# A change to a kernel

A Trainium2 kernel in raw Bass. Each change is traced through the code before it is run; then its result is given, and at the end why.

## The inputs

From the reference program:

~~~python
D_MODEL = 1024
BATCH = 1
SEQ = 256
DEPTH = 2
N_A_LAYERS = DEPTH // 2
N_B_LAYERS = DEPTH - N_A_LAYERS
D_FF = 2816
CONV_WIDTH = 3
N_HEADS = 16
N_KV_GROUPS = 4
HEADS_PER_GROUP = N_HEADS // N_KV_GROUPS
HEAD_DIM = D_MODEL // N_HEADS
N_BRANCH = 3
CMP_BLOCK = 32
CMP_STRIDE = 16
CMP_HIDDEN = 2 * HEAD_DIM
SLC_BLOCK = 64
N_SELECT = 16
WINDOW = 512
Q_BLOCK = 128
N_BUCKETS = 32
MAX_EXACT = N_BUCKETS // 2
MAX_DISTANCE = 4096
EPS = 1e-6
NEG = -1e30
BIG = 1e30
QBLK = 128
NORM_EPS = 1e-6
ROPE_BASE = 10000.0
MAX_POS_OFFSET = 4096
A_HEADS = 8
A_HEAD_DIM = 64
IDX_HEADS = 4
IDX_DIM = 64
DSA_TOPK = 256
A_WIDTH = A_HEADS * A_HEAD_DIM
B_HEADS = 4
B_QK_DIM = 64
B_V_DIM = 128
RET_CHUNK = 128
B_WIDTH = B_HEADS * B_V_DIM
C_HEADS = 4
C_QK_DIM = 64
C_V_DIM = 128
C_WIDTH = C_HEADS * C_V_DIM
D_HEADS = 8
D_NOPE_DIM = 64
D_ROPE_DIM = 32
D_V_DIM = 64
D_Q_LORA = 256
D_KV_LORA = 128
D_WIDTH = D_HEADS * D_V_DIM
EVEN_MIX_WIDTH = A_WIDTH + B_WIDTH
EVEN_IN = sum(EVEN_WIDTHS)
def setup_inputs(seed=0):
    out = dict(first_inputs(seed))
    for name, value in second_inputs(seed + 1).items():
        if name != "x":
            out[name + "_2"] = value
    return out
def setup_inputs(seed=0):
    import zlib
    import numpy as np
    out = dict(_drawn_inputs(seed))
    spreads = {}
    factors = {'ffn2_norm': 3.116,
     'attn_q_norm': 7.746,
     'kv_norm': 5.181,
     'k_norm': 7.448,
     'cmp_pe_k': 4.583,
     'post_norm_2': 3.446,
     'diff_subln_2': 6.727,
     'mla_q_norm_2': 8.0,
     'mla_kv_norm_2': 8.0}
    for name, (base, spread) in spreads.items():
        noise = np.random.default_rng([zlib.crc32(name.encode()), seed]).standard_normal(out[name].shape)
        drawn = base * np.exp(spread * noise) if base else spread * noise
        out[name] = __import__('jax').numpy.asarray(drawn.astype(out[name].dtype))
    for name, factor in factors.items():
        out[name] = (out[name] * factor).astype(out[name].dtype)
    return out
~~~

## The kernel

This version passes the check below. Parts that the changes do not touch are left out, as marked.

~~~python
from contextlib import ExitStack
import numpy as np
import concourse.bass as bass
from concourse import mybir
F32 = mybir.dt.float32
F32R = mybir.dt.float32r
BF16 = mybir.dt.bfloat16
I32 = mybir.dt.int32
ALU = mybir.AluOpType
ACT = mybir.ActivationFunctionType
AX = mybir.AxisListType.X
P = 128
T = 256
D = 1024
KT = D // P
FF = 2816
FC = FF // P
# ... lines 18 to 24 left out
NC = 15
LAM_INIT = 0.8 - 0.6 * float(np.exp(-0.3))
SQRT_D = 0.125
PI_A, PI_B = 6.28125, 1.93500518798828125e-3
# ... lines 29 to 35 stand in the diff
BW = 383
G_FFN1_0, G_FFN1_1, G_MIX_0, G_MIX_1, G_FFN2_0, G_FFN2_1, G_PRE_0, G_PRE_1, G_POST_0, G_POST_1, G_KV = range(11)
def shape_constants():
    c = np.zeros((P, C_W), np.float32)
    i = np.arange(P)
    c[:, C_ID:C_ID + P] = np.eye(P)
    c[:, C_BLK:C_BLK + P] = (i[:, None] // 64 == i[None, :] // 64)
    c[:, C_ONE:C_ONE + P] = 1.0
    for m in range(P):
        lo = m % 64 < 32
        c[m + 32 if lo else m - 32, C_PB + m] = -1.0 if lo else 1.0
    for m in range(64, 96):
        lo = m < 80
        c[m + 16 if lo else m - 16, C_PD + m] = -1.0 if lo else 1.0
    k = np.arange(T)
    c[:, C_M:C_M + T] = np.where(k[None, :] <= P + i[:, None], 0.0, NEG)
    c[:, C_M + T:C_M + 384] = np.where(i[None, :] <= i[:, None], 0.0, NEG)
    for h in range(4):
# ... lines 54 to 56 left out
        c[:, C_DEC + 384 * h:C_DEC + 384 * h + T] = dec
        c[:, C_DEC + 384 * h + T:C_DEC + 384 * (h + 1)] = dec[:, :P]
# ... lines 59 to 74 left out
def build(nc, a, out):
    ctx = ExitStack()
    with ctx:
# ... lines 78 to 80 left out
        def S(name):
            if name not in sems:
                sems[name] = ctx.enter_context(nc.semaphore(name))
            return sems[name]
# ... lines 85 to 90 left out
        cst = sb("cst", [P, C_W])
# ... lines 92 to 94 left out
        onehot = sb("onehot", [33, 2 * EW])
        rb = sb("rb", [33, 16])
        vecs = arena[:, 11].rearrange("p (a b) -> p a b", a=2)
        par = sb("par", [P, 160])
# ... lines 99 to 107 left out
        posi = arena[:, 10].bitcast(I32)
        angles, turn = (arena[:, 8], arena[:, 12]), arena[:, 9]
        rope = sb("rope", [P, 4, T])
        eps = sb("eps", [P, 1])
        lut = sb("lut", [P, 1])
# ... lines 113 to 120 left out
        rln = sb("rln", [P, T])
# ... lines 122 to 132 left out
        bank = [ctx.enter_context(nc.psum_tensor(f"bank{i}", [P, 512], F32)) for i in range(8)]
# ... lines 134 to 148 left out
        frow = t384[:, :, :, :].rearrange("p a b c -> p (a b c)")
# ... lines 150 to 170 left out
        MIX = {"nsa": [qT[:, i] for i in range(8)],
# ... lines 172 to 175 left out
        w1s = (pbuf[:, :, :].rearrange("p a c -> p (a c)")[:, 0:16 * P].rearrange("p (j c) -> p j c", c=P),
# ... lines 177 to 240 left out
        PARAMS = []
        row = 0
        for w, n in (("ffn1_norm", 16), ("mix_norm", 16), ("ffn2_norm", 16), ("pre_norm_2", 16), ("post_norm_2", 16)):
            PARAMS.append((vecs[row:row + n, 0, :], a[w].rearrange("a (t p) -> (a t) p", p=P)))
            row += n
        PARAMS.append((vecs[80:88, 0, :], a["kv_norm"].rearrange("(t p) -> t p", p=P)))
        PARAMS.append((vecs[88:112, 0, :], a["conv_w"][0].rearrange("w (t p) -> (w t) p", p=P)))
        PARAMS.append((vecs[112:113, 0, :], a["diff_subln_2"]))
        PARAMS.append((vecs[113:115, 0, :], a["mla_q_norm_2"][0].rearrange("(t p) -> t p", p=P)))
        PARAMS.append((vecs[115:116, 0, :], a["mla_kv_norm_2"]))
        for half in range(2):
            c = slice(64 * half, 64 * half + 64)
            PARAMS.append((vecs[116:117, 0, c], a["attn_q_norm"]))
            PARAMS.append((vecs[117:120, 0, c], a["k_norm"]))
            PARAMS.append((w2k[:, c], a["cmp_w2_k"]))
# ... lines 256 to 262 stand in the diff
            wa, wb = Ring("a"), Ring("b")
            def load_in(f, i, u):
                wa.wait_free(sp, i, u)
                s = wa.slot(u)
                for g in range(2):
                    sp.dma_start(raw_a[:, s, :, g * P:(g + 1) * P], ffn_in[f][:, :, g, bass.ds(i * T + u * P, P)]
                                 ).then_inc(wa.loaded[s], 16)
# ... lines 270 to 285 stand in the diff
                wb.advance(FC)
            def load_conv():
                def load(i, u):
                    load_groups(i, u, 0, (0, 1))
                    sp.wait_ge(S("b_lo"), wb.n + u + 1 + 2 * i)
                    s = wb.slot(u)
                    sp.dma_start(raw_b[:, s], conv_out[:, bass.ds(i * 2 + u, 1), :].rearrange("p a c -> p (a c)")
                                 ).then_inc(wb.loaded[s], 16)
                    load_groups(i, u, 1, (2,))
                def load_groups(i, u, j, groups):
                    wa.wait_free(sp, 2 * i, 2 * u + j)
                    s = wa.slot(j)
                    for k, g in enumerate(groups):
                        sp.dma_start(raw_a[:, s, :, k * P:(k + 1) * P],
                                     conv_in[:, :, g, bass.ds(i * T + u * P, P)]).then_inc(wa.loaded[s], 16)
                chunks(sp, KT, load)
# ... lines 302 to 306 left out
            def load_a(dst, src):
                wa.wait_free(sp)
                s = wa.slot()
                sp.dma_start(dst(s), src).then_inc(wa.loaded[s], 16)
                wa.advance()
            def load_rows(w):
                v = kmaj(w)
                for c in range(KT):
                    sp.wait_ge(S("b_lo"), wb.n + 1)
                    s = wb.slot()
                    sp.dma_start(raw_b[:, s], v[:, c, :]).then_inc(wb.loaded[s], 16)
                    wb.advance()
            for tt in range(2):
                sp.dma_start(xn[:, tt, :], a["x"][0, tt * P:(tt + 1) * P, :]).then_inc(S("x_loaded"), 16)
# ... lines 321 to 330 stand in the diff
            load_cols(q_w, Q_COLS)
            load_ffn_first(3)
            load_rows(a["attn_w_o"][0])
            load_ffn(3)
            load_cols(even_w, EVEN_COLS)
            sp.wait_ge(S("rot_ready"), 1)
            sp.dma_start(uq, kmaj(a["mla_w_uq_2"][0])).then_inc(S("latent_w_loaded"), 16)
            sp.dma_start(ukv, a["mla_w_ukv_2"][0]).then_inc(S("latent_w_loaded"), 16)
# ... lines 339 to 341 left out
            for j in range(4):
                half, tt = j // 2, j % 2
                c = slice(half * 512, (half + 1) * 512)
                sp.wait_ge(S("y_copied"), j + 1)
                sp.dma_start(out[0, tt * P:(tt + 1) * P, c], xn[:, tt, c]).then_inc(S("y_stored"), 16)
            sp.wait_ge(S("y_stored"), 64)
            sp.wait_ge(S("bias_stored"), 128)
        def fm(chunk, dst, func=ACT.Copy):
            return (chunk, [("F", 0, lambda w: w[:, 0:P], P), ("F", T, lambda w: w[:, P:T], P)],
                    lambda act, b: act.activation(dst.rearrange("p t c -> p (t c)"), b[:, :], func))
        def nat(chunk, col, n, dst, func=ACT.Copy):
            return (chunk, [("N", T * tt, lambda w: w[:, col:col + n], tt) for tt in range(2)],
                    lambda act, b: act.activation(dst, b[:, :].rearrange("p (t c) -> p t c", t=2)[:, :, 0:n], func))
# ... lines 355 to 385 left out
        def nsa_units():
            units = []
            for pair in range(8):
                maps = []
                for h in (2 * pair, 2 * pair + 1):
# ... lines 391 to 397 left out
                    for br in range(2):
                        src = kT if (g % 2) * 64 == half else kS
# ... lines 400 to 446 left out
        def _(pe):
            wb = Ring("b")
            n = dict(rn=0, sq=0, sqn=0, pj=0, ffn=0, hid=0, sa=0, ps=0, res=4)
            mm = nc.tensor.matmul
            pe.sem_inc(wb.free, 2)
            def sum_squares(nacc, w, mat, src=None):
                src = sqs[:, :] if src is None else src
                n["sq"] += 1
                pe.wait_ge(S("sq_ready"), n["sq"])
                pe.wait_ge(S("rt_ready"), n["rn"])
# ... lines 457 to 461 left out
            def sum_residual():
                pe.wait_ge(S("rt_ready"), n["rn"])
# ... lines 464 to 473 left out
            def sum_pairs():
                n["ps"] += 2
                pe.wait_ge(S("pairs_ready"), n["ps"])
                pe.wait_ge(S("rt_ready"), n["rn"])
# ... lines 478 to 485 left out
            def mm3(dst, wh, wl, xh, xl, start, stop):
                mm(dst, wh, xh, start=start, stop=False)
                mm(dst, wh, xl, start=False, stop=False)
                return mm(dst, wl, xh, start=False, stop=stop)
            def open_bank(b):
                mm(bank[b][:, :], zero[:, 0:P], zero[:, :], start=True, stop=False)
            def close_bank(b):
                return mm(bank[b][:, :], zero[:, 0:P], zero[:, :], start=False, stop=True)
            def open_acc():
                for b in range(4):
                    mm(bank[b][:, :], zero[:, 0:P], zero[:, :], start=True, stop=False)
            def add_rows(i, u, xh, xl, chunks):
# ... lines 498 to 500 left out
                for o in range(KT):
                    c = slice(o * P, (o + 1) * P)
                    m = mm3(acc(o), wbh[:, s, c], wbl[:, s, c], xh, xl, False, False)
                    if o == KT - 1:
                        m.then_inc(wb.free, 1)
# ... lines 506 to 512 stand in the diff
                    pe.wait_ge(S("gs_ready"), n["ffn"] + u + 1 + 2 * i)
                    s, at = (n["sa"] + u) % 2, 4 + (n["ffn"] + u) % 2
                    b = bank[at]
                    if i is FIRST and u == 0:
                        for k in range(KT):
                            wait_hn(k)
                            if k == 0:
                                open_bank(at)
                            for g in range(2):
                                c = slice(g * P, (g + 1) * P)
                                mm3(b[:, g * T:(g + 1) * T], wah[:, s, k, c], wal[:, s, k, c],
                                    hnh[:, k, :], hnl[:, k, :], False, False)
                        close_bank(at).then_inc(S("gu_ready"), 1)
                        return
                    for g in range(2):
                        c = slice(g * P, (g + 1) * P)
                        for k in range(KT):
                            m = mm3(b[:, g * T:(g + 1) * T], wah[:, s, k, c], wal[:, s, k, c],
                                    hnh[:, k, :], hnl[:, k, :], k == 0, k == KT - 1)
                    m.then_inc(S("gu_ready"), 1)
                def down(i, u):
                    pe.wait_ge(S("hid_ready"), n["ffn"] + u + 3 + 2 * i)
                    hs = (n["hid"] + u) % 2
                    add_rows(i, u, hidh[:, hs, :], hidl[:, hs, :], FC)
# ... lines 537 to 542 stand in the diff
                n["res"] += 4
                for k in ("ffn", "hid", "sa"):
                    n[k] += FC
                wb.advance(FC)
            def conv():
                n["hn"] += 4
                def gates_in(i, u):
# ... lines 550 to 561 left out
                                    hnh[:, k, :], hnl[:, k, :], False, False)
                        close_bank(b).then_inc(S("bc_ready"), 1)
                    for g, dst in enumerate((bank[b][:, 0:T], bank[b][:, T:2 * T], bank[b + 1][:, 0:T])):
                        if i is FIRST and u == 0 and g < 2:
                            continue
                        if g != 1:
                            pe.wait_ge(S("a_lo"), n["sa"] + 2 * u + g // 2 + 1 + 4 * i)
                        s, c = (n["sa"] + g // 2) % 2, slice(g % 2 * P, g % 2 * P + P)
                        for k in range(KT):
                            m = mm3(dst, wah[:, s, k, c], wal[:, s, k, c], hnh[:, k, :], hnl[:, k, :],
# ... lines 572 to 574 left out
                    m.then_inc(S("v_ready"), 1)
# ... lines 576 to 588 left out
            def project(name, between=lambda chunk: None):
                jobs = JOBS[name]
                for idx, (chunk, parts, _) in enumerate(jobs):
# ... lines 592 to 618 left out
            def attend(name, between=lambda st: None):
                maps = flat(name)
                M, m0_, u0_ = len(maps), MBASE[name], UBASE[name]
                for st in range(M + LAG + 1):
# ... lines 623 to 654 left out
                    if st >= LAG + 1:
# ... lines 656 to 665 left out
                        if m["kind"] == "full":
                            mm(o[row:row + dv, 0:T], m["v"][0], pt[:, 0:T], start=first, stop=False)
                            x = mm(o[row:row + dv, P:T], m["v"][1], pt[:, T:384], start=False, stop=last)
# ... lines 669 to 676 stand in the diff
                    for tt in range(2):
# ... lines 678 to 691 stand in the diff
            def kv_between(c):
                if c == 2:
                    for i in range(2):
                        for b in range(NC):
                            at = EW + 224 + P * i - 16 * b
                            x = mm(bank[1][:, (i * NC + b) * 16:(i * NC + b + 1) * 16], onehot[:, at:at + P], rb[:, :],
# ... lines 698 to 702 left out
            pe.wait_ge(S("cmp_w_loaded"), 32)
            for v in range(2):
                pe.wait_ge(S("blk_ready"), 8 * (v + 1))
                if v == 1:
                    pe.wait_ge(S("rt_ready"), n["rn"])
                for j in range(16):
                    x = mm(bank[7 - v][:, 0:60], w1s[v][:, j, :], blk[:, v, j, :], start=j == 0, stop=j == 15)
                x.then_inc(S("cmp_ready"), 1)
            ffn(sums=False)
# ... lines 712 to 740 left out
            def retention_scores(heads):
                for h in heads:
# ... lines 743 to 748 left out
                    mm(b[:, T:384], k[:, P:T], q[:, P:T], start=True, stop=True).then_inc(S("ret_s"), 1)
# ... lines 750 to 759 left out
            def even_between(c):
# ... lines 761 to 774 left out
                elif c == 7:
                    pe.wait_ge(S("pj_evac"), PJ["q"] + 7)
                    pe.wait_ge(S("rt_ready"), n["rn"])
# ... lines 778 to 796 left out
            def odd_between(c):
# ... lines 798 to 814 left out
                elif c == 6:
                    pe.wait_ge(S("rt_ready"), n["rn"])
# ... lines 817 to 829 left out
                elif c == 9:
                    for j in range(4):
                        pe.wait_ge(S("k96_evac"), j + 1)
                        mm(bank[j][0:96, :], cst[0:96, C_PD:C_PD + 96], q96[0:96, 2 * j:2 * j + 2, :],
# ... lines 834 to 850 left out
        def _(act):
            link = Link(act, "act_link")
# ... lines 853 to 862 stand in the diff
                act.activation(wah[:, s, :, 0:w], raw_a[:, wa.slot(u), :, 0:w], ACT.Copy).then_inc(S("a_hi"), 1)
            def hi_b(i=0, u=0):
# ... lines 865 to 867 left out
                act.activation(wbh[:, s], raw_b[:, s], ACT.Copy).then_inc(S("b_hi"), 1)
            def hi_first(kind, u):
                if kind == "ffn":
                    hi_a(2, T, 0, u)
                elif kind == "conv":
                    conv_hi(0, 0, u)
                else:
                    hi_a(1, COLS[kind][u][1], 0, u)
            def first_two(kind):
                for u in range(2):
                    hi_first(kind, u)
            def conv_hi(i, u, j):
                s, parts = wa.slot(j), 2 - j
                act.wait_ge(wa.loaded[s], wa.base[s] + 16 * parts * (u + 1) + 32 * parts * i)
                act.activation(wah[:, (n["sa"] + j) % 2, :, 0:parts * P], raw_a[:, s, :, 0:parts * P], ACT.Copy
                               ).then_inc(S("a_hi"), 1)
            def squares(srcs):
                dst = sqs[:, :]
                at = 0
                act.wait_ge(S("ss_ready"), n["rn"])
# ... lines 888 to 891 left out
            def take_root(w, inv):
                act.wait_ge(S("ss_ready"), n["rn"] + 1)
                act.wait_ge(S("rt_used"), n["rn"])
                act.activation(rt[:, 0:w], bank[6][:, 0:w], ACT.Sqrt, bias=eps[:, 0:1], scale=inv
                               ).then_inc(S("rt_ready"), 1)
# ... lines 897 to 901 left out
            def root_residual(src, wait):
                link(act.activation(lut[:, :], eps[:, :], ACT.Sqrt))
                act.wait_ge(S("ss_ready"), n["rn"])
# ... lines 905 to 908 left out
                act.wait_ge(S("ss_ready"), n["rn"] + 1)
                act.wait_ge(S("rt_used"), n["rn"])
                act.activation(rt[:, 0:T], bank[6][:, 0:T], ACT.Sqrt, bias=eps[:, 0:1], scale=1.0 / D
                               ).then_inc(S("rt_ready"), 1)
                n["rn"] += 1
# ... lines 914 to 918 left out
            def gained(g, j):
                for t in (2 * j, 2 * j + 1):
                    x = act.activation(hnh[:, t, :], hres[:, t, :], ACT.Copy, scale=gains[:, g, t:t + 1])
# ... lines 922 to 926 left out
            def deferred_norm(g):
                act.wait_ge(S("ss_ready"), n["rn"])
                for j in range(4):
                    act.wait_ge(S("res_ready"), 4 * n["res"] + 1 + j)
                    gained(g, j)
# ... lines 932 to 940 stand in the diff
                               ).then_inc(S("rt_ready"), 1)
                n["rn"] += 1
            def split_norm():
                act.wait_ge(S("pj_ready"), n["pj"])
                for j in range(4):
                    n["nf"] += 1
                    act.wait_ge(S("nf_ready"), n["nf"])
                    act.activation(hnh[:, 2 * j:2 * j + 2, :], sqm[:, 2 * j:2 * j + 2, :], ACT.Copy
                                   ).then_inc(S("hnh_ready"), 1)
            def ffn(after, sums=True, tasks={}):
                hi_b()
                def step(i, u, more_a=True, more_b=True, last=None):
                    gs = (n["ffn"] + u) % 2
                    act.wait_ge(S("gs_ready"), n["ffn"] + u + 3 + 2 * i)
                    act.activation(silu[:, gs, :], tmp[:, gs, 0:T], ACT.Silu).then_inc(S("silu_ready"), 1)
                    if more_a:
                        hi_a(2, T, i, u + 2)
                    if last is not None:
                        hi_first(after, last)
                    if more_b:
                        hi_b(i, u + 1)
                if sums:
                    act.wait_ge(S("gu_ready"), n["ffn"] + 1)
                    hi_a(2, T, 0, 2)
                    root_pairs()
                    link(act.activation(lut[:, :], eps[:, :], ACT.Silu))
                head = 2 + max(tasks, default=0) // 2 * 2
                for c in range(head):
                    step(c // 2, c % 2, more_a=c > 0 or not sums)
                    if c in tasks:
                        tasks[c]()
                with act.Fori(head // 2, FC // 2 - 1) as i:
                    for u in range(2):
                        step(i, u)
                n["sa"] += FC
                wa.advance(FC, 2)
                step(FC // 2 - 1, 0, False, True, 0)
                step(FC // 2 - 1, 1, False, False, 1)
                n["ffn"] += FC
                wb.advance(FC)
            def conv(after):
                hi_b()
                def step(i, u):
                    act.wait_ge(S("bc_ready"), u + 1 + 2 * i)
                    conv_hi(i, u + 1, 0)
                    act.wait_ge(S("v_ready"), u + 1 + 2 * i)
                    conv_hi(i, u + 1, 1)
                    hi_b(i, u + 1)
                act.wait_ge(S("bc_ready"), 1)
                conv_hi(0, 1, 0)
                act.wait_ge(S("v_ready"), 1)
# ... lines 992 to 994 left out
                step(0, 1)
                with act.Fori(1, KT // 2 - 1) as i:
                    for u in range(2):
                        step(i, u)
                step(KT // 2 - 1, 0)
                n["sa"] += 2 * KT
                conv_advance(wa)
# ... lines 1002 to 1009 stand in the diff
                    act.wait_ge(S("pj_ready"), n["pj"] + 1)
                    evac(act, bank[4 + n["pj"] % 2]).then_inc(S("pj_evac"), 1)
# ... lines 1012 to 1025 left out
            def attend(name, between=lambda st: None):
                maps = flat(name)
                M, m0_ = len(maps), MBASE[name]
                for st in range(M + LAG):
                    between(st)
                    if st >= LAG:
# ... lines 1032 to 1036 left out
                        if maps[st - LAG][0]["kind"] == "full":
                            x = act.activation(ptb[:, g % 2, :], b[:, 0:384], ACT.Copy)
                        else:
                            x = act.activation(ptb[0:NC, g % 2, 0:T], b[0:NC, 0:T], ACT.Copy)
                        x.then_inc(S("pt_copied"), 1)
                    if st < M:
# ... lines 1043 to 1045 left out
                        cuts = ((0, T, 1), (T, 384, 0)) if maps[st][0]["kind"] == "full" else \
                            ((0, NC, 0), (NC, 2 * NC, 1))
                        for lo, hi, i in cuts:
                            x = act.activation(pbuf[:, r, lo:hi], pbuf[:, r, lo:hi], ACT.Exp,
# ... lines 1050 to 1068 stand in the diff
                return [(x[:, 2 * j:2 * j + 2, :].rearrange("p t c -> p (t c)"), 512)]
            def kv_between(c):
                if c == 3:
                    act.wait_ge(S("bias_ready"), 1)
                    act.activation(tcmp[:, 0:480], bank[1][:, 0:480], ACT.Copy).then_inc(S("tcmp_copied"), 1)
# ... lines 1074 to 1079 left out
            first_two("ffn")
# ... lines 1081 to 1086 left out
            ffn("q", sums=False)
# ... lines 1088 to 1107 left out
            def even_between(c):
# ... lines 1109 to 1115 left out
                elif c in (7, 9):
                    for h in ((0, 1) if c == 7 else (2, 3)):
                        act.wait_ge(S("ret_o"), h + 1)
                        act.activation(bqk[:, h, :], bank[6 + h % 2][:, 0:T], ACT.Copy).then_inc(S("ret_out"), 1)
# ... lines 1120 to 1133 left out
            def odd_between(c):
# ... lines 1135 to 1142 left out
                elif c == 5:
                    for j in range(4):
                        act.wait_ge(S("q96_mm"), j + 1)
                        act.activation(q96[0:96, 2 * j:2 * j + 2, :].rearrange("p t c -> p (t c)"),
                                       bank[j][0:96, :], ACT.Copy).then_inc(S("q96_evac"), 1)
                elif c == 6:
                    act.wait_ge(S("mv_mm"), 1)
                    for tt in range(2):
                        act.activation(mv[:, tt, :], bank[6 + tt][:, :], ACT.Copy).then_inc(S("mv_evac"), 1)
                elif c == 7:
                    for j in range(4):
                        act.wait_ge(S("k96_mm"), j + 1)
                        act.activation(k96[0:64, 2 * j:2 * j + 2, :].rearrange("p t c -> p (t c)"),
                                       bank[j][0:64, :], ACT.Copy).then_inc(S("k96_evac"), 1)
# ... lines 1157 to 1171 left out
        def _(v):
            link = Link(v, "dve_link")
            n = dict(rn=0, ffn=0, hid=0, acc=0, sa=0, ra=0, gh=0, sqn=0)
            v.sem_inc(S("a_free"), 2)
            v.sem_inc(S("hid_ready"), 2)
            v.sem_inc(S("gs_ready"), 2)
            v.sem_inc(S("conv_ready"), 2)
            def inverse_root(w, dst=rstd):
                v.wait_ge(S("rt_ready"), n["rn"] + 1)
                link(v.reciprocal(dst[:, 0:w], rt[:, 0:w]))
                v.sem_inc(S("rt_used"), 1)
                n["rn"] += 1
# ... lines 1184 to 1193 left out
            def lo_a(w=T, i=0, u=0):
# ... lines 1195 to 1199 left out
                v.sem_inc(S("a_free"), 1)
            def lo_first(kind, u):
                lo_a(T if kind == "ffn" else (T, P)[u] if kind == "conv" else COLS[kind][u][1], 0, u)
            def first_two(kind):
                for u in range(2):
                    lo_first(kind, u)
# ... lines 1206 to 1255 left out
            def ffn(after, sums=True, tasks={}):
                if sums:
                    inverse_root(T, rln)
                def step(i, u, more=True):
                    hs, gs = (n["hid"] + u) % 2, (n["ffn"] + u) % 2
                    v.wait_ge(S("gu_ready"), n["ffn"] + u + 1 + 2 * i)
                    v.tensor_tensor(tmp[:, gs, :].rearrange("p (g c) -> p g c", g=2),
                                    bank[4 + gs][:, :].rearrange("p (g c) -> p g c", g=2),
                                    rln[:, None, :].to_broadcast([P, 2, T]), ALU.mult).then_inc(S("gs_ready"), 1)
                    v.wait_ge(S("silu_ready"), n["ffn"] + u + 1 + 2 * i)
                    link(v.tensor_tensor(hf[:, hs, :], silu[:, gs, :], tmp[:, gs, T:2 * T], ALU.mult))
                    v.wait_ge(wb_free, WB["n"] + u + 1 + 2 * i)
                    split(hidh[:, hs, :], hidl[:, hs, :], hf[:, hs, :]).then_inc(S("hid_ready"), 1)
                    if more:
                        lo_a(T, i, u + 2)
                head = max(tasks, default=-1) // 2 * 2 + 2
                for c in range(head):
                    step(c // 2, c % 2)
                    if c in tasks:
                        tasks[c]()
                base = link.n - 2 * head
                with v.Fori(head // 2, FC // 2 - 1) as i:
                    for u in range(2):
                        link.n = i * 4 + (base + 2 * u)
                        step(i, u)
                link.n = base + 2 * (FC - 2)
                advance_a(FC)
                step(FC // 2 - 1, 0, False)
                lo_first(after, 0)
                step(FC // 2 - 1, 1, False)
                n["ffn"] += FC
                n["hid"] += FC
                WB["n"] += FC
# ... lines 1289 to 1309 stand in the diff
                    for w in (1, 0):
                        link(v.scalar_tensor_tensor(y, ub[:, w:w + T], convw[:, w, bass.ds(c, 1)], y,
                                                    ALU.mult, ALU.add))
                    link(v.tensor_tensor(hf[:, hs, :], bank[b][:, 0:T], y, ALU.mult))
# ... lines 1314 to 1321 stand in the diff
                    v.wait_ge(S("a_hi"), at)
                    v.tensor_tensor(wal[:, s, :, 0:w], raw_a[:, (n["ra"] + j) % 2, :, 0:w],
# ... lines 1324 to 1331 stand in the diff
                link.n = base + 8 * (KT - 2)
                step(KT // 2 - 1, 0)
                advance_a(2 * KT)
                step(KT // 2 - 1, 1, False)
                n["hid"] += KT
                WB["n"] += KT
            def attend(name, between=lambda st: None):
                maps = flat(name)
                M, m0_, u0_ = len(maps), MBASE[name], UBASE[name]
                for st in range(M + LAG + 2):
# ... lines 1342 to 1363 left out
                    if 1 <= st <= M:
# ... lines 1365 to 1373 left out
                        lo, hi = (T, 384) if m["kind"] == "full" else (0, NC)
                        v.wait_ge(S("rs_ready"), g + 1)
                        v.tensor_scalar(pbuf[:, r, lo:hi], pbuf[:, r, lo:hi], rs[:, r, 0:1], None, ALU.mult
                                        ).then_inc(S("p0_scaled"), 1)
                    if st >= LAG + 2 and maps[st - LAG - 2][4]:
                        g, ui = m0_ + st - LAG - 2, maps[st - LAG - 2][1]
                        _, tile, gate = STAGES[name][ui]
                        dst = MIX[name][tile]
                        v.wait_ge(S("pv_done"), g + 1)
                        src = bank[4 + (u0_ + ui) % 2][:, 0:T]
                        if gate is None:
                            x = v.tensor_copy(dst, src)
                        else:
                            x = v.tensor_tensor(dst, src, gate, ALU.mult)
                        x.then_inc(S("o_evac"), 1)
                        if name != "odd" or tile >= 4:
                            v.wait_ge(S("o_evac"), u0_ + ui + 1)
                            last = split(hnh[:, tile, :], hnl[:, tile, :], dst)
                return last
            def mix_rest():
                for c in range(2, KT):
                    v.wait_ge(S("b_hi"), WB["n"] + c + 1)
                    v.tensor_tensor(wbl[:, c % 2], raw_b[:, c % 2], wbh[:, c % 2].bitcast(F32), ALU.subtract
                                    ).then_inc(S("b_lo"), 1)
# ... lines 1398 to 1417 stand in the diff
                link(v.tensor_scalar(turn[:, :], ang, 1.0 / (2 * np.pi), MAGIC, ALU.mult, ALU.add))
                link(v.tensor_scalar(turn[:, :], turn[:, :], -MAGIC, None, ALU.add))
                for part in (PI_A, PI_B, PI_C):
                    link(v.scalar_tensor_tensor(ang, turn[:, :], -part, ang, ALU.mult, ALU.add))
                link(v.tensor_scalar(ang, ang, float(np.float32(3.14159)), float(np.float32(-3.14159)),
                                     ALU.min, ALU.max))
                v.sem_inc(S("ang_ready"), 1)
            def cosines(i):
                v.wait_ge(S("sin_ready"), i + 1)
# ... lines 1427 to 1435 stand in the diff
            residual(1.0, G_FFN2_0)
            lo_first("ffn", 1)
            ffn("kv")
            residual(0.5)
            lo_first("kv", 1)
            norm(G_KV)
            v.tensor_copy(rln[:, :], rstd[:, 0:T])
            def kv_between(c):
                if c in (3, 5):
                    r = (c - 3) // 2
                    inverse_root(512)
# ... lines 1447 to 1449 left out
            v.sem_inc(S("kT_ready"), 1)
            for j in range(4):
                gained_lo(G_FFN1_1, j)
            first_two("ffn")
            ffn("q", sums=False)
            residual(0.5)
            lo_first("q", 1)
# ... lines 1457 to 1472 left out
            v.sem_inc(S("nsa_in"), 1)
# ... lines 1474 to 1487 left out
            def index_sums(heads):
                for h in heads:
# ... lines 1490 to 1497 left out
                    v.sem_inc(S("score_done"), 1)
# ... lines 1499 to 1504 left out
            def group_norm(j):
                inverse_root(512)
                r2 = bqk[:, 2 * j:2 * j + 2, :].rearrange("p t c -> p (t c)")
# ... lines 1508 to 1510 left out
            SPANS = {1: (0, T), 0: (T, P)}
            def best(tt, rounds):
                lo, w = SPANS[tt]
# ... lines 1514 to 1524 left out
            def even_between(c):
# ... lines 1526 to 1530 left out
                elif c == 3:
                    rotate(2)
                    rotate(3)
                    v.sem_inc(S("rot_ready"), 1)
# ... lines 1535 to 1547 left out
                elif c == 10:
                    v.wait_ge(S("gn_sum"), 1)
                    for j in range(2):
                        r2 = bqk[:, 2 * j:2 * j + 2, :].rearrange("p t c -> p (t c)")
                        link(v.scalar_tensor_tensor(r2, bank[2 + j][:, :], -1.0 / P, r2, ALU.mult, ALU.add))
                        v.sem_inc(S("gn_centered"), 1)
# ... lines 1554 to 1568 left out
            v.sem_inc(S("dsa_in"), 1)
# ... lines 1570 to 1582 left out
            def odd_between(c):
                if c == 0:
# ... lines 1585 to 1588 left out
                    v.sem_inc(S("lam_in"), 1)
# ... lines 1590 to 1599 left out
                elif c == 4:
                    v.wait_ge(S("dkr_swap"), 1)
                    link(v.tensor_tensor(tmp[r, 0, 0:T], bank[7][r, 0:T], rope[r, 3, :], ALU.mult))
                    v.sem_inc(S("dkr_turned"), 1)
# ... lines 1604 to 1617 left out
            v.sem_inc(S("odd_in"), 1)
            def c_norm(st):
                if st in (C_DONE - 3, C_DONE + 1):
                    v.wait_ge(S("o_evac"), UBASE["odd"] + (2 if st < C_DONE else 4))
                    v.sem_inc(S("c_out"), 1)
# ... lines 1623 to 1640 left out
        def _(g):
            g.sem_inc(S("b_lo"), 2)
            n = dict(hn=0, b=0, sa=0)
            def after_first_a(name):
                g.wait_ge(S("a_lo"), n["sa"] + 2)
                n["sa"] += {"ffn": FC, "conv": 2 * KT}[name]
# ... lines 1647 to 1661 left out
            g.memset(rb[32:33, :], 1.0).then_inc(S("rb_one"), 1)
            g.dma_start(onehot[:, :], a["onehot"]).then_inc(S("onehot_loaded"), 16)
            g.dma_start(rb[0:32, :], a["rel_bias"]).then_inc(S("onehot_loaded"), 16)
# ... lines 1665 to 1673 stand in the diff
                                frow[0:16, None, 0:BW].to_broadcast([16, 16, BW])).then_inc(S("bias_stored"), 16)
            n["b"] += FC
            after_first_a("conv")
            rows(KT)
            after_first_a("ffn")
            rows(FC)
            norm()
            n["sa"] += len(KV_COLS)
            g.wait_ge(S("pj_evac"), 2)
# ... lines 1683 to 1689 stand in the diff
                        src = raw if gr % 2 == b else raws
                        r = slice(64 * b, 64 * b + 64)
                        t = src[r, 2 * w + gr // 2]
# ... lines 1693 to 1699 left out
            def diagonals(u):
                for lo, w, off in ((0, T, 127), (T, P, 127 + P)):
                    g.dma_start(t384[:, u % 2, :, lo:lo + w],
# ... lines 1703 to 1709 left out
            def attend(name):
                for st, (m, ui, *_) in enumerate(flat(name)):
# ... lines 1712 to 1716 left out
                    lo, hi = (0, T) if m["kind"] == "full" else (NC, 2 * NC)
# ... lines 1718 to 1740 left out
def kernel(**inputs):
# ... lines 1742 to 1744 left out
    consts, onehot = shape_constants()
# ... lines 1746 to 1754 left out
~~~

## The check

Each version is built for the chip and then run in the instruction-level simulator with its race detector on. The run must end, and the outputs must be finite and agree with the reference within bounds. A version can fail by a data race, a semaphore race, a deadlock, NaN or inf, wrong values, a read of memory that it has not written, or a refusal by the build. The simulator fills memory that was never written with NaN and refuses most reads of bytes that still belong to an earlier tile. The race detector takes semaphore waits and drains, with what follows from them, as order. Queue order serves between TensorE's matmuls and transposes, except in the row-tile case below; on another engine it does not order a compute instruction's write after an earlier compute instruction's read, whatever the distance. It also counts as data races, when nothing orders them, two engines on one PSUM bank and 32-partition quadrant, reads included; two matmuls from different row tiles of one tiling mode into one bank and quadrant; and two Pool instructions in which different Q7 cores both read or both write the same 16 partitions, the cores being counted from each operand's start partition. A wait on an engine's compute instruction covers its earlier compute instructions. Most reads of SBUF or PSUM bytes last written under another tensor's name are refused, padding included.

## Change 1, to the kernel above

~~~diff
--- before.py
+++ after.py
@@ -29,7 +29,7 @@
 PI_C = 2 * np.pi - PI_A - PI_B
 MAGIC = 12582912.0
 FIRST = 0
-C_ID, C_BLK, C_PB, C_PD, C_ONE, C_M, C_DEC, C_FRB, C_FRD, C_PM = (
+C_ID, C_ONE, C_BLK, C_PB, C_PD, C_M, C_DEC, C_FRB, C_FRD, C_PM = (
     0, 128, 256, 384, 512, 640, 1024, 1024 + 4 * 384, 1025 + 4 * 384, 1026 + 4 * 384)
 C_W = C_PM + 1
 EW = 511
@@ -256,7 +256,7 @@
         for i, w in enumerate(("cmp_pe_k", "cmp_pe_v")):
             PARAMS.append((vecs[16 * i:16 * i + 16, 1, :], a[w].rearrange("(j b) d -> j (b d)", b=2)))
         PARAMS.append((w2v[:, :], a["cmp_w2_v"]))
-        NPAR = len(PARAMS)
+        NPAR, NGAIN = len(PARAMS), 6
         block = ctx.enter_context(nc.Block())
         @block.sync
         def _(sp):
@@ -270,16 +270,20 @@
             def load_ffn_first(f):
                 for u in range(2):
                     load_in(f, 0, u)
-            def load_ffn(f):
+            def load_ffn(f, extra={}):
                 def load_out(i, u):
                     sp.wait_ge(S("b_lo"), wb.n + u + 1 + 2 * i)
                     s = wb.slot(u)
                     sp.dma_start(raw_b[:, s], ffn_out[f][:, bass.ds(i * 2 + u, 1), :].rearrange("p a c -> p (a c)")
                                  ).then_inc(wb.loaded[s], 16)
-                with sp.Fori(0, FC // 2 - 1) as i:
-                    for u in range(2):
-                        load_out(i, u)
-                        load_in(f, i, u + 2)
+                cuts = [0] + sorted(extra) + [FC // 2 - 1]
+                for lo, hi in zip(cuts, cuts[1:]):
+                    if lo in extra:
+                        extra[lo]()
+                    with sp.Fori(lo, hi) as i:
+                        for u in range(2):
+                            load_out(i, u)
+                            load_in(f, i, u + 2)
                 for u in range(2):
                     load_out(FC // 2 - 1, u)
                 wa.advance(FC, 2)
@@ -321,10 +325,11 @@
             load_ffn_first(0)
             load_ffn(0)
             load_conv()
-            for v, w in enumerate(("cmp_w1_k", "cmp_w1_v")):
-                sp.dma_start(w1s[v], a[w].rearrange("(j p) c -> p j c", p=P)).then_inc(S("cmp_w_loaded"), 16)
+            def load_cmp(v):
+                sp.dma_start(w1s[v], a[("cmp_w1_k", "cmp_w1_v")[v]].rearrange("(j p) c -> p j c", p=P)
+                             ).then_inc(S("cmp_w_loaded"), 16)
             load_ffn_first(1)
-            load_ffn(1)
+            load_ffn(1, {3: lambda: load_cmp(0), 6: lambda: load_cmp(1)})
             load_cols(kv_w, KV_COLS)
             load_ffn_first(2)
             load_ffn(2)
@@ -506,7 +511,7 @@
                     if last and o % 2:
                         mm(bank[o // 2][:, :], zero[:, 0:P], zero[:, :], start=False, stop=True
                            ).then_inc(S("acc_ready"), 1)
-            def ffn(sums=True):
+            def ffn(sums=True, extra=lambda: None):
                 n["hn"] += 4
                 def up(i, u):
                     pe.wait_ge(S("a_lo"), n["sa"] + u + 1 + 2 * i)
@@ -537,6 +542,7 @@
                 def after_first():
                     if sums:
                         sum_pairs()
+                    extra()
                     pe.wait_ge(S("res_ready"), n["res"])
                     open_acc()
                 staged(pe, FC, up, down, after_first)
@@ -669,8 +675,13 @@
                         else:
                             x = mm(o[row:row + dv, 0:T], m["v"], pt[0:NC, 0:T], start=first, stop=last)
                         x.then_inc(S("pv_done"), 1)
+            pe.wait_ge(S("const_loaded"), 16)
+            pe.wait_ge(S("gains_loaded"), 16 * NGAIN)
+            pe.transpose(bank[6][:, 0:88], vecs[0:88, 0, :], cst[0:88, C_ID:C_ID + 88]).then_inc(S("par_turned"), 1)
+            pe.wait_ge(S("onehot_loaded"), 32)
+            pe.wait_ge(S("rb_one"), 1)
+            mm(bank[7][0:16, 0:EW], rb[:, :], onehot[:, 0:EW], start=True, stop=True).then_inc(S("rows_ready"), 1)
             pe.wait_ge(S("x_loaded"), 32)
-            pe.wait_ge(S("const_loaded"), 16)
             pe.wait_ge(S("zero_ready"), 1)
             for j in range(4):
                 for t in range(2):
@@ -678,14 +689,13 @@
                         x = pe.transpose(bank[j][:, t * T + tt * P:t * T + (tt + 1) * P],
                                          xn[:, tt, (2 * j + t) * P:(2 * j + t + 1) * P], ident)
                 x.then_inc(S("xt_ready"), 1)
-            pe.wait_ge(S("params_loaded"), 16 * NPAR)
-            pe.transpose(bank[7][:, 0:120], vecs[0:120, 0, :], cst[0:120, C_ID:C_ID + 120])
-            pe.transpose(bank[7][:, 128:160], vecs[0:32, 1, :], cst[0:32, C_ID:C_ID + 32]
-                         ).then_inc(S("par_turned"), 1)
-            pe.wait_ge(S("onehot_loaded"), 32)
-            pe.wait_ge(S("rb_one"), 1)
-            mm(bank[6][0:16, 0:EW], rb[:, :], onehot[:, 0:EW], start=True, stop=True).then_inc(S("rows_ready"), 1)
-            ffn()
+            def rest_of_parameters():
+                pe.wait_ge(S("params_loaded"), 16 * (NPAR - NGAIN))
+                pe.transpose(bank[6][:, 0:120], vecs[0:120, 0, :], cst[0:120, C_ID:C_ID + 120])
+                pe.transpose(bank[6][:, 128:160], vecs[0:32, 1, :], cst[0:32, C_ID:C_ID + 32]
+                             ).then_inc(S("par_turned"), 1)
+            pe.wait_ge(S("bias_copied"), 1)
+            ffn(extra=rest_of_parameters)
             conv()
             ffn()
             norm()
@@ -853,10 +863,9 @@
             n = dict(rn=0, pj=0, ffn=0, acc=0)
             wa, wb = Ring("a"), Ring("b")
             n["sa"] = 0
-            act.dma_start(cst[:, :], a["consts"]).then_inc(S("const_loaded"), 16)
-            act.dma_start(posi[:, :], a["positions_2"].to_broadcast([P, T])).then_inc(S("pos_loaded"), 16)
-            for dst, src in PARAMS:
-                act.dma_start(dst, src).then_inc(S("params_loaded"), 16)
+            act.dma_start(cst[:, 0:C_BLK], a["consts"][:, 0:C_BLK]).then_inc(S("const_loaded"), 16)
+            for dst, src in PARAMS[:NGAIN]:
+                act.dma_start(dst, src).then_inc(S("gains_loaded"), 16)
             def hi_a(parts=1, w=T, i=0, u=0):
                 wa.wait_loaded(act, i, u, parts)
                 s = (n["sa"] + u) % 2
@@ -932,9 +941,11 @@
                     if j:
                         square_residual(j - 1)
                 square_residual(3)
+                load_root()
                 n["res"] += 1
+            def load_root():
+                link(act.activation(lut[:, :], eps[:, :], ACT.Sqrt))
             def root_pairs():
-                link(act.activation(lut[:, :], eps[:, :], ACT.Sqrt))
                 act.wait_ge(S("ss_ready"), n["rn"] + 1)
                 act.wait_ge(S("rt_used"), n["rn"])
                 act.activation(rt[:, 0:T], bank[7][:, T:2 * T], ACT.Sqrt, bias=eps[:, 0:1], scale=1.0 / D
@@ -1002,8 +1013,6 @@
                 wb.advance(KT)
                 act.wait_ge(S("bc_ready"), KT)
                 hi_first(after, 0)
-                act.wait_ge(S("v_ready"), KT)
-                hi_first(after, 1)
             def project(name, between=lambda chunk: None):
                 jobs = JOBS[name]
                 for idx, (chunk, _, evac) in enumerate(jobs):
@@ -1050,19 +1059,25 @@
                                                bias=nmx[:, r, i:i + 1], accum_out=sm[:, r, i:i + 1])
                         x.then_inc(S("exp_ready"), 1)
             act.wait_ge(S("eps_ready"), 1)
-            first_two("ffn")
+            load_root()
+            act.wait_ge(S("rows_ready"), 1)
+            act.activation(frow[0:16, 0:EW], bank[7][0:16, 0:EW], ACT.Copy).then_inc(S("bias_copied"), 1)
             act.wait_ge(S("par_ready"), 1)
             deferred_norm(G_FFN1_0)
-            act.wait_ge(S("rows_ready"), 1)
-            act.activation(frow[0:16, 0:EW], bank[6][0:16, 0:EW], ACT.Copy).then_inc(S("bias_copied"), 1)
+            first_two("ffn")
+            for dst, src in PARAMS[NGAIN:]:
+                act.dma_start(dst, src).then_inc(S("params_loaded"), 16)
+            act.dma_start(cst[:, C_BLK:C_W], a["consts"][:, C_BLK:C_W]).then_inc(S("rest_loaded"), 16)
+            act.dma_start(posi[:, :], a["positions_2"].to_broadcast([P, T])).then_inc(S("rest_loaded"), 16)
             def sines(i):
                 act.wait_ge(S("ang_ready"), i + 1)
                 act.activation(rope[:, 2 * i, :], angles[i], ACT.Sin, scale=0.5)
                 act.activation(rope[:, 2 * i + 1, :], angles[i], ACT.Sin).then_inc(S("sin_ready"), 1)
-            ffn("conv", tasks={2: lambda: sines(0), 3: lambda: sines(1)})
+            ffn("conv", tasks={4: lambda: sines(0), 5: lambda: sines(1)})
             deferred_norm(G_MIX_0)
             conv("ffn")
             deferred_norm(G_FFN2_0)
+            hi_first("ffn", 1)
             ffn("kv")
             norm()
             def pair(x, j):
@@ -1289,21 +1304,17 @@
             wb_free = S("b_free")
             WB = dict(n=0)
             def conv(after):
-                inverse_root(T, rln)
                 r2 = rstd[:, 0:T]
                 link(v.memset(tmp[:, 0, 0:2], 0.0))
-                link(v.tensor_tensor(r2, rln[:, :], rln[:, :], ALU.mult))
-                def step(i, u, more=True):
+                def step(i, u, more=True, ahead=True):
                     c = 2 * i + u
                     hs = (n["hid"] + u) % 2
                     b = 4 + 2 * u
                     ub, y = tmp[:, 0, 0:T + 2], tmp[:, 1, 0:T]
                     v.wait_ge(S("bc_ready"), u + 1 + 2 * i)
                     link(v.tensor_tensor(silu[:, u, :], bank[b][:, T:2 * T], r2, ALU.mult))
-                    if more:
+                    if more and ahead:
                         lo_conv(i, u + 1, 0)
-                    else:
-                        lo_first(after, 0)
                     v.wait_ge(S("v_ready"), u + 1 + 2 * i)
                     link(v.tensor_tensor(ub[:, 2:T + 2], silu[:, u, :], bank[b + 1][:, 0:T], ALU.mult))
                     link(v.tensor_scalar(y, ub[:, 2:T + 2], convw[:, 2, bass.ds(c, 1)], None, ALU.mult))
@@ -1314,8 +1325,10 @@
                     link(v.tensor_tensor(hf[:, hs, :], hf[:, hs, :], rln[:, :], ALU.mult))
                     v.wait_ge(wb_free, WB["n"] + u + 1 + 2 * i)
                     split(hidh[:, hs, :], hidl[:, hs, :], hf[:, hs, :]).then_inc(S("conv_ready"), 1)
-                    if more:
+                    if more and ahead:
                         lo_conv(i, u + 1, 1)
+                    if not more:
+                        lo_first(after, 0)
                 def lo_conv(i, u, j):
                     at = n["sa"] + 2 * u + j + 1 + 4 * i
                     s, w = (n["sa"] + j) % 2, (2 - j) * P
@@ -1324,8 +1337,14 @@
                                     wah[:, s, :, 0:w].bitcast(F32), ALU.subtract).then_inc(S("a_lo"), 1)
                     v.wait_ge(S("a_lo"), at)
                     v.sem_inc(S("a_free"), 1)
+                for j in range(2):
+                    lo_conv(0, 1, j)
+                inverse_root(T, rln)
+                link(v.tensor_tensor(r2, rln[:, :], rln[:, :], ALU.mult))
                 base = link.n
-                with v.Fori(0, KT // 2 - 1) as i:
+                step(0, 0, ahead=False)
+                step(0, 1)
+                with v.Fori(1, KT // 2 - 1) as i:
                     for u in range(2):
                         link.n = i * 16 + (base + 8 * u)
                         step(i, u)
@@ -1398,20 +1417,23 @@
                 WB["n"] += KT
             v.memset(eps[:, :], EPS).then_inc(S("eps_ready"), 1)
             v.memset(zero[:, :], 0.0).then_inc(S("zero_ready"), 1)
+            v.wait_ge(S("par_turned"), 1)
+            v.tensor_copy(par[:, 0:88], bank[6][:, 0:88]).then_inc(S("par_ready"), 1)
             for j in range(4):
                 v.wait_ge(S("xt_ready"), j + 1)
                 v.tensor_copy(hres[:, 2 * j:2 * j + 2, :].rearrange("p t c -> p (t c)"), bank[j][:, :]
                               ).then_inc(S("res_ready"), 1)
-            v.wait_ge(S("const_loaded"), 16)
-            v.wait_ge(S("par_turned"), 1)
-            v.tensor_copy(par[:, 0:120], bank[7][:, 0:120])
-            link(v.tensor_copy(par[:, 128:160], bank[7][:, 128:160]))
-            v.sem_inc(S("par_ready"), 1)
-            lo_first("ffn", 0)
+            v.wait_ge(S("par_ready"), 1)
             for j in range(4):
                 gained_lo(G_FFN1_0, j)
+            lo_first("ffn", 0)
             add_pairs()
             lo_first("ffn", 1)
+            def copy_parameters():
+                v.wait_ge(S("par_turned"), 2)
+                v.tensor_copy(par[:, 88:120], bank[6][:, 88:120])
+                link(v.tensor_copy(par[:, 128:160], bank[6][:, 128:160]))
+                v.sem_inc(S("par_ready"), 1)
             def reduce_angle(ang, col):
                 link(v.tensor_copy(ang, posi[:, :]))
                 link(v.tensor_scalar(ang, ang, cst[:, col:col + 1], None, ALU.mult))
@@ -1427,9 +1449,11 @@
                 c = rope[:, 2 * i, :]
                 link(v.tensor_tensor(c, c, c, ALU.mult))
                 link(v.tensor_scalar(c, c, -2.0, 1.0, ALU.mult, ALU.add))
-            v.wait_ge(S("pos_loaded"), 16)
-            ffn("conv", tasks={1: lambda: reduce_angle(angles[0], C_FRB), 2: lambda: reduce_angle(angles[1], C_FRD),
-                               4: lambda: cosines(0), 5: lambda: cosines(1)})
+            def first_angle():
+                v.wait_ge(S("rest_loaded"), 32)
+                reduce_angle(angles[0], C_FRB)
+            ffn("conv", tasks={1: copy_parameters, 3: first_angle, 4: lambda: reduce_angle(angles[1], C_FRD),
+                               6: lambda: cosines(0), 7: lambda: cosines(1)})
             residual(0.5, G_MIX_0)
             lo_first("conv", 1)
             conv("ffn")
@@ -1665,9 +1689,10 @@
             g.wait_ge(S("rb_one"), 1)
             g.dma_start(lamp[:, :, :], a["diff_lambda_2"].to_broadcast([P, 4, 64])).then_inc(S("lamp_loaded"), 16)
             after_first_a("ffn")
-            g.wait_ge(S("bias_copied"), 1)
             for c in range(FC):
                 lo_b(c // 2, c % 2)
+                if c == 1:
+                    g.wait_ge(S("bias_copied"), 1)
                 if c % 2 and c < 16:
                     q = slice(8 * (c - 1), 8 * (c + 1))
                     g.dma_start(fscr[q].rearrange("q h m -> h q m"),
@@ -1683,7 +1708,7 @@
             for d in range(2):
                 g.dma_start(raws[64 * d:64 * d + 64], raw[64 - 64 * d:128 - 64 * d]).then_inc(S("swap_raw"), 16)
             g.wait_ge(S("swap_raw"), 32)
-            g.wait_ge(S("par_ready"), 1)
+            g.wait_ge(S("par_ready"), 2)
             for w in range(2):
                 for gr in range(4):
                     for b in range(2):
~~~

### Trace

1. Hunks in order.
- Constants: `C_ONE` moves to columns 128–255; `C_BLK`, `C_PB`, `C_PD` to 256, 384, 512.
- `NGAIN = 6` splits `PARAMS`.
- `load_ffn(f, extra)` cuts its `Fori`; `load_cmp` moves inside `load_ffn(1, ...)` (`w1s`, `cmp_w_loaded`).
- PE start: gain transpose into bank 6, bias rows into bank 7, the other parameters later through `extra` into bank 6.
- ACT start: `cst` in two DMAs, `gains_loaded`, `rest_loaded`; `load_root` moves; `hi_first("ffn", 1)` moves past `deferred_norm`; tasks at 4 and 5.
- DVE: `lo_conv(0, 1, j)` ahead of `inverse_root`, two conv steps unrolled, `lo_first(after, 0)` later, parameter copy in two parts, tasks at 1, 3, 4, 6, 7.
- Pool: `bias_copied` wait at c == 1; `par_ready` waits for 2.

2. Column split. The first DMA fills `cst[:, 0:C_BLK]`, columns 0–255: `C_ID` and `C_ONE`. Early PE readers use `cst[0:88, C_ID:C_ID + 88]` and `ident` after `const_loaded` 16; `sum_pairs` presumably uses ones, also covered. Does anything read columns from 256 on before the second DMA lands? The first printed one is `cst[:, col:col + 1]` with `C_FRB`, behind `v.wait_ge(S("rest_loaded"), 32)`, the full count of two DMAs. PE reads of `C_BLK` and `C_PD` come after ffn 0, whose later `hid_ready` waits are met by DVE instructions issued behind that wait. Ordered by consequence.

3. Gains. The first six `PARAMS` are five of 16 rows (0–79) and `kv_norm` at rows 80–87: 88 rows, 6 × 16 = 96 increments, as waited. `G_KV` = 10 takes columns 80–87, so gains need exactly `par[:, 0:88]`. DVE copies them after `par_turned` 1 and raises `par_ready`; ACT waits for 1 before `deferred_norm`, and DVE waits for it itself before `gained_lo`.

4. Is bank 6 rewritten while DVE still copies columns 0–87? `rest_of_parameters` waits `params_loaded` 16 × (NPAR − 6). ACT issues those DMAs after `act.wait_ge(S("par_ready"), 1)`, so their completion implies that the DVE copy finished. Rows 0–87 of `vecs` were already waited for by PE under `gains_loaded`; 88–119 and the second half come under `params_loaded`. The new DMA writes touch other rows or the other half than the first transpose read.

5. Is `vecs` overwritten now that it lives longer? It is `arena[:, 11]`; the angle work uses slots 8, 9, 10 and 12, none of them 11. The declaration of `sqm` and the other arena users are left out, so nothing more is printed. Slots 8, 9, 10 and 12 served early in ffn 0 already.

6. Bank 7. The rows matmul writes `bank[7][0:16, 0:EW]`, ACT copies it, and PE waits `bias_copied` 1 before `ffn`, hence before `sum_pairs` writes what `root_pairs` reads at `bank[7][:, T:2 * T]`. The late transposes go to bank 6, so ACT's root read meets no PE write there. Conv with u = 1 uses banks 6 and 7; its gates need hn from after `residual`, which DVE issues after `copy_parameters`, whose second copy is linked.

7. Start-up cycle? PE needs gains, then onehot and `rb_one` from Pool, whose printed lines wait on nothing there. ACT waits `rows_ready`, then `par_ready`, then `res_ready`, which DVE raises from `xt_ready`. DVE waits `par_turned` first, which PE raises before the x transposes. After `deferred_norm`, ACT runs `first_two`, raising `a_hi`; DVE's `lo_first("ffn", 0)` now stands after `gained_lo`, so it waits on nothing behind it. `add_pairs` needs only squares from `deferred_norm`. PE's `extra` stalls only on DMAs already past those points. No cycle.

8. Tasks in ffn 0. DVE head = 7 // 2 * 2 + 2 = 8; the loop runs i = 4..9. `base = link.n - 2 * head` gives link.n = base + 16 at i = 4, matching the real count with task links included. ACT head = 2 + 4 = 6, loop 3..9. ACT task 4 needs `ang_ready` 1 from DVE task 3; task 5 needs 2 from DVE task 4, while ACT step 5 needs DVE's step 5 multiply, later than task 4. DVE tasks 6 and 7 need `sin_ready` 1 and 2 from ACT steps 4 and 5. DVE task 1 needs `par_turned` 2 from PE's `after_first`, which does not depend on it.

9. `lo_conv(0, 1, j)` early: may it overwrite `wal` that PE still reads? The old place had bc_ready and v_ready waits. at = sa + 3 and sa + 4; `a_hi` reaches those only by ACT's `conv_hi(0, 1, 0)` after `bc_ready` 1 and `conv_hi(0, 1, 1)` after `v_ready` 1. The order follows from that. PE's first gates need `lo_first` results and hn, so no root is needed beforehand; whether the sums stand behind them is in left-out lines, but `staged` with `after_first` and the old root-then-lo order fit only that.

10. Conv link count: one for silu, one for ub, one for y, two in the loop over w, two for hf, and a split that counts one, as ffn's 2 per step shows: 8. Unrolled steps reach base + 16; the loop at i = 1 sets 1 × 16 + base, at i = 2 base + 32; the end sets base + 48 for step 6. Consistent. `step(0, 0, ahead=False)` skips lo; `step(0, 1)` does `lo_conv(0, 2, j)`, at = sa + 5 and sa + 6, no gap. The memset of `tmp` before the root is linked, and earlier readers of `tmp[:, 0, 0:2]` were waited through `silu_ready`.

11. The removed `act.wait_ge(S("v_ready"), KT)`: does `hi_first("ffn", 1)` overwrite `wah` slot 1 under PE? It now follows `deferred_norm`, which waits `res_ready`; DVE raises that from finished accumulators, after every conv matmul on PE. That is stronger than the old wait. DVE's `lo_first("ffn", 1)` follows `residual`, and ACT's `deferred_norm` does not need it. Moving `lo_first(after, 0)` behind the split delays `a_free` but of DVE's increments PE's last `down` waits only for `conv_ready`.

12. `load_ffn(1)`: cuts [0, 3, 6, 10], loops 0–2, 3–5, 6–9, cmp loads before i = 3 and 6; trips total 10 as before. Without extra, cuts are [0, 10]. The w1s bytes were already resident during ffn 1, so a later write meets no new user; PE waits `cmp_w_loaded` 32 afterwards.

13. `load_root` leaves Sqrt preloaded; only the warm-up moved, since each activation names its function. The `lut` writes are linked. Pool's first frow DMA is at c = 1, after the `bias_copied` wait in that trip. `par_ready` 2 is raised in ffn 0, long before Pool's wait.

14. Forecast: no fault found in the printed lines. The riskiest new access is the second transpose into bank 6 beside the DVE copy, closed by `pe.wait_ge(S("params_loaded"), 16 * (NPAR - NGAIN))` through ACT's `par_ready` wait. The residual risk is the unprinted arena layout. A pass is expected.

Verdict before the run: it passes the check (chance of passing: 86 in 100).

### Result

The version failed with a data race.

~~~text
PsumBankConflict: PSUM bank conflict (core 0): PE WRITE(bank7) and the earlier Activation READ(bank7) both use PSUM bank 7, partitions 0-31, and nothing orders them: the earlier instruction is Activation instruction #128 and engine PE is only synchronized with Activation instructions through #127.
Prior Instruction I-6502 : ACT Activation wait:S[rt_used]>=1 out=[dt.float32@rt_set:[[512, 128], [1, 256]]] in=[dt.float32@bank7_set+256:[[512, 128], [1, 256]], dt.float32@eps_set:[[1, 128], [1, 1]], 0.0009765625, 0] func=ActivationFunctionType.Sqrt  update:S[rt_ready]++1
Current Instruction I-1171 :  PE Matmult wait:S[a_lo]>=R[PE_tmp_1168] out=[dt.float32@bank7_set:[[512, 128], [1, 256]]] in=[dt.float32r@hnh_set:[[2048, 128], [1, 256]], dt.float32r@wah_set+2048:[[4096, 128], [1, 128]]] start_tensor_calc=True stop_tensor_calc=False tile_size=(128, 128) tile_position=(0, 0) 
~~~

## Trying a fix

The PE line writes `bank7` columns 0 to 255 from `wah` slot 1, first 128 columns, `hnh` tile 0: conv's `g == 2` with `u == 1`, where `bank[b + 1]` is bank 7. The Activation line is the Sqrt of `root_pairs`, reading `bank7` from column 256; its `rt_used` wait for 1 marks conv's root, the second. Different columns still share a bank. The matmul waits for `a_lo` at `sa` + 4, raised by `lo_conv(0, 1, 1)`. That used to follow `inverse_root`, whose `rt_ready` wait carried the order. The change hoists both `lo_conv` calls above it, so `a_lo` now covers only ACT's `conv_hi(0, 1, 1)`, likely #127, not root #128. A repair can order the bank 7 write after the root. A direct PE wait does so and keeps the hoist; moving `lo_conv(0, 1, 1)` back would undo half. Banks 4 to 6 hold no operand of this root.

~~~diff
--- before.py
+++ after.py
@@ -573,4 +573,6 @@
                         if g != 1:
                             pe.wait_ge(S("a_lo"), n["sa"] + 2 * u + g // 2 + 1 + 4 * i)
+                        if g == 2 and u == 1:
+                            pe.wait_ge(S("rt_ready"), n["rn"])
                         s, c = (n["sa"] + g // 2) % 2, slice(g % 2 * P, g % 2 * P + P)
                         for k in range(KT):
~~~

PE now waits for conv's Sqrt before its first write to bank 7, and later trips find the count already met. No new cycle arises: the passing version imposed the same order through DVE. The count rests on left-out lines of `sum_pairs`, which likely raise `n["rn"]` after the sums, as the printed wait before the `v == 1` matmuls also assumes. Were it raised only after the `u == 1` gates are traced, the race would stay. Later phases have not run yet, so a hidden fault there is the larger risk. Chance of passing: 79 in 100.

The patched version passed the check.

The run confirms the added wait and its count, which rested on left-out lines of `sum_pairs`; the patched version was not run on a chip. The patch cures the fault and gives up only the overlap of conv's root with the first `u == 1` value gate and with what PE issues behind that gate. "its first write to bank 7" is false: the bias rows matmul writes bank 7 earlier. "covers only" is too: the wait covers ACT's earlier instructions as well.

## Why change 1 failed

The deciding rule, in the check's text and the PSUM page, is that two engines may not be on one bank and quadrant unordered, disjoint columns included. Before the change, DVE's wait inside `inverse_root` stood ahead of every `lo_conv`, and that alone protected the value gate.

The Trainium skill's PSUM page reports `PSUM_COLLISION` and mostly wrong read data for overlapping TensorE writes and ScalarE reads, so on a chip the root could read wrong data when the two overlap (not run).

The trace in hindsight. Step 9 went wrong. It asked only whether `wal` could be overwritten early, answered that for the first gates "no root is needed beforehand", and never asked what the old order of `inverse_root` before `lo_conv` had been giving PE. Step 6 had both halves of the conflict in hand: `root_pairs` reads `bank[7][:, T:2 * T]`, and "Conv with u = 1 uses banks 6 and 7". It never set them against each other: it answered the second with hn from `residual`, which orders the parameter copies but not conv's own root, taken after hn.

ACT's place for conv's root is left out, but the ffn prints its cast `hi_a(2, T, 0, 2)` before `root_pairs()`, a sign that a cast need not stand behind the root. Step 14 then placed the remaining risk in the unprinted arena layout and in bank 6, and so missed bank 7.

To carry over. When an increment is hoisted above a wait on the same engine, list what its consumers learned through that wait; here PE's `a_lo` wait also kept its bank 7 write behind ACT's root read.
